# A change to a kernel

A Trainium2 kernel in raw Bass. Each change is traced through the code before it is run; then its result is given, and at the end why.

## The inputs

From the reference program:

~~~python
D_MODEL = 1024
BATCH = 1
SEQ = 256
DEPTH = 2
HY_WIDTH = 768
HY_EMB = 33
HY_FFN = 64
HY_FAST_DECAY_PCT = 0.3
HY_SLOW_DECAY_PCT = 1.5
HY_TARGET = 1e-2
HEAD_DIM = 64
ATT_GROUPS = ((128, 1), (512, 4), (2048, 16))
HEADS_PER_GROUP = 4
N_HEADS = HEADS_PER_GROUP * len(ATT_GROUPS)
ATT_WIDTH = N_HEADS * HEAD_DIM
ATT_OUT = HEADS_PER_GROUP * HEAD_DIM
ROPE_THETA = 10000.0
N_BRANCHES = 2
IN_SPLITS = (3 * HY_WIDTH, ATT_WIDTH, ATT_WIDTH, ATT_WIDTH, D_MODEL, D_MODEL)
IN_COLS = sum(IN_SPLITS)
N_EXPERTS = 16
N_GROUPS = 4
EXPERTS_PER_GROUP = N_EXPERTS // N_GROUPS
TOP_K = 2
D_EXPERT = 512
NORM_EPS = 1e-6
MASK_VALUE = -1e30
kernel_name = "hybrid_hyena_dilated_attn_grouped_moe_encoder"
_drawn_inputs = setup_inputs
def setup_inputs(seed: int = 0) -> dict:
    key = jax.random.key(seed)
    ks = iter(jax.random.split(key, 32))
    def nrm(shape, scale):
        return jax.random.normal(next(ks), shape, jnp.float32) * scale
    D, E, F = D_MODEL, N_EXPERTS, D_EXPERT
    C3 = 3 * HY_WIDTH
    return {
        "x": nrm((BATCH, SEQ, D), 1.0),
        "c": nrm((BATCH, D), 1.0),
        "norm1_g": 1.0 + nrm((DEPTH, D), 0.02),
        "norm2_g": 1.0 + nrm((DEPTH, D), 0.02),
        "w_ada": nrm((DEPTH, D, 6 * D), D ** -0.5),
        "b_ada": nrm((DEPTH, 6 * D), 0.02),
        "w_in": nrm((DEPTH, D, IN_COLS), D ** -0.5),
        "w_sc": nrm((DEPTH, 3, C3), 3 ** -0.5),
        "b_sc": nrm((DEPTH, C3), 0.02),
        "hf_w1": nrm((DEPTH, HY_EMB, HY_FFN), HY_EMB ** -0.5),
        "hf_b1": nrm((DEPTH, HY_FFN), 0.1),
        "hf_w2": nrm((DEPTH, HY_FFN, HY_FFN), HY_FFN ** -0.5),
        "hf_b2": nrm((DEPTH, HY_FFN), 0.1),
        "hf_w3": nrm((DEPTH, HY_FFN, HY_FFN), HY_FFN ** -0.5),
        "hf_b3": nrm((DEPTH, HY_FFN), 0.1),
        "hf_w4": nrm((DEPTH, HY_FFN, 2 * HY_WIDTH), 0.01),
        "hf_freq": 1.0 + nrm((DEPTH, HY_FFN), 0.01),
        "hy_bias": nrm((DEPTH, HY_WIDTH), 0.5),
        "w_br_h": nrm((DEPTH, HY_WIDTH, D), HY_WIDTH ** -0.5),
        "w_br_a": nrm((DEPTH, ATT_OUT, D), ATT_OUT ** -0.5),
        "w_out": nrm((DEPTH, D, D), D ** -0.5),
        "router_w": nrm((D, E), D ** -0.5),
        "router_bias": nrm((E,), 0.01),
        "moe_w1": nrm((DEPTH, E, D, F), D ** -0.5),
        "moe_w3": nrm((DEPTH, E, D, F), D ** -0.5),
        "moe_w2": nrm((DEPTH, E, F, D), F ** -0.5),
        "final_g": 1.0 + nrm((D,), 0.02),
    }
def setup_inputs(seed=0):
    import zlib
    import numpy as np
    out = dict(_drawn_inputs(seed))
    spreads = {}
    factors = {'hf_freq': 8.0, 'final_g': 2.796}
    for name, (base, spread) in spreads.items():
        noise = np.random.default_rng([zlib.crc32(name.encode()), seed]).standard_normal(out[name].shape)
        drawn = base * np.exp(spread * noise) if base else spread * noise
        out[name] = __import__('jax').numpy.asarray(drawn.astype(out[name].dtype))
    for name, factor in factors.items():
        out[name] = (out[name] * factor).astype(out[name].dtype)
    return out
~~~

## The kernel

This version passes the check below. Parts that the changes do not touch are left out, as marked.

~~~python
from collections import deque
from contextlib import ExitStack
import numpy as np
import concourse.bass as bass
from concourse import mybir
F32 = mybir.dt.float32
I32 = mybir.dt.int32
ALU = mybir.AluOpType
ACT = mybir.ActivationFunctionType
AX = mybir.AxisListType
P = 128
D = 1024
SEQ = 256
DEPTH = 2
NT = SEQ // P
ND = D // P
HY = 768
NH_CH = HY // P
NSC = 3 * NH_CH
EMB = 33
FFN = 64
HD = 64
HALF = HD // 2
GROUPS = 3
HPG = 4
# ... lines 26 to 30 left out
CLASS = SEQ // CLASSES
# ... lines 32 to 38 left out
NF = FE // P
EPS = 1e-6
# ... lines 41 to 51 left out
W = 512
# ... lines 53 to 55 left out
SCALE = HD ** -0.5
N_ADA = 6 * D // W
IN_A = 9
N_EARLY = 4
N_LATE = 10
# ... lines 61 to 67 stand in the diff
LAST = {(0, EXTRA): 3, (0, EXTRA + 1): 3, (0, EXTRA + 2): 1, (0, EXTRA + 3): 1, (1, EXTRA + 2): 3, (1, EXTRA + 3): 3}
C_ID = 0
# ... lines 70 to 93 left out
R_WSC = R_N1 + ND
R_BSC = R_WSC + 3 * NSC
# ... lines 96 to 169 left out
def trunk_kernel(nc, t, out):
    with ExitStack() as ctx:
        def sb(name, shape, dt=F32):
            return ctx.enter_context(nc.sbuf_tensor(name, shape, dt))
# ... lines 174 to 179 left out
        hT = sb("hT", [P, ND, SEQ])
# ... lines 181 to 189 left out
        hy = wide[:, 0:2 * 8 * W - D]
        g1b = wide[:, 2 * 8 * W - D:2 * 8 * W]
# ... lines 192 to 215 left out
        bT = sb("bT", [P, DEPTH, 6 * ND])
        b2 = sb("b2", [P, DEPTH, 2, ND])
        n2 = sb("n2", [P, DEPTH, ND])
        hvT = sb("hvT", [DEPTH * FFN, 4])
        modT = sb("modT", [P, 6 * ND])
        A1 = sb("A1", [P, ND])
        A2 = sb("A2", [P, ND])
# ... lines 223 to 229 stand in the diff
        shifted = stat[:, 4:8, :].rearrange("p a b -> p (a b)").rearrange("p (k e) -> p k e", k=ND)
        shift_sum, shift_logit = stat[:, 8, 0:NE], stat[:, 9, 0:NE]
        crow = stat[0:ND, 8:12, :].rearrange("k a b -> k (a b)")
        prob = hy[:, 0:UNITS * KEYS].rearrange("p (u n) -> p u n", u=UNITS)
        order_i = sb("order_i", [P, NE], I32)
        over_i = sb("over_i", [P, 1], I32)
        AREA = 6656
        area = sb("area", [P, AREA])
# ... lines 238 to 269 left out
        merged = region(NT * D).rearrange("p (t d) -> p t d", t=NT)
        mT = xn[:, :, :].rearrange("p t d -> p (t d)").rearrange("p (k n) -> p k n", k=ND)
        mtmp = region(W)
        keep1, keep5 = [area[:, AREA - 4 * W + b * HW:AREA - 4 * W + (b + 1) * HW] for b in range(2)]
        both16, both15 = mtmp[:, 0:HW], mtmp[:, HW:W]
        def chunks(a, n):
            return a.rearrange("p (k n) -> p k n", n=n)
        half_h, half_d = NH_CH // 2, ND // 2
        sums_x = [chunks(hy[:, at:at + half_h * P], P)
                  for at in (4 * HY, 4 * HY + half_h * P, 5 * HY + NH_CH * SEQ, 5 * HY + NH_CH * SEQ + half_h * P)]
        sums_h = [chunks(hy[:, 12 * W:13 * W], P), chunks(hy[:, 13 * W:14 * W], P),
                  chunks(area[:, AREA - W:AREA], P), chunks(hy[:, 10 * W:11 * W], P)]
# ... lines 282 to 287 stand in the diff
        selg = [region(NT * P).rearrange("p (t s) -> p t s", t=NT) for _ in range(2)]
        selh = region(NT * P).rearrange("p (t s) -> p t s", t=NT)
# ... lines 290 to 293 left out
        yS = region(D)
# ... lines 295 to 315 left out
        part = turned_in[:, ND * 32:].rearrange("p (t s) -> p t s", t=NT)
# ... lines 317 to 331 left out
        bank = [ctx.enter_context(nc.psum_tensor(f"bank{i}", [P, 512], F32)) for i in range(8)]
        ident = cst[:, C_ID:C_ID + P]
# ... lines 334 to 371 left out
        a_chain = sem("a_chain")
# ... lines 373 to 379 left out
        v_A1 = sem("v_A1")
# ... lines 381 to 390 left out
        p_tr = sem("p_tr")
# ... lines 392 to 417 left out
        p_sev = sem("p_sev")
        a_sev = sem("a_sev")
        v_sev = sem("v_sev")
        v_sum = sem("v_sum")
        v_mix = sem("v_mix")
        v_br = sem("v_br")
        p_mt = sem("p_mt")
        a_mt = sem("a_mt")
        p_wo = sem("p_wo")
        v_wo = sem("v_wo")
# ... lines 428 to 430 left out
        v_sse = sem("v_sse")
# ... lines 432 to 480 left out
        for L in range(DEPTH):
# ... lines 482 to 515 left out
        def slot(L, kind, b, half=None):
            space, u, value, _ = plan[L, kind, b, half]
            return space, slot_in[u], value
        def released(L, kind, b, half):
# ... lines 520 to 523 left out
            if kind == "in":
# ... lines 525 to 528 left out
                if b < IN_A:
                    return p_v, L * 3 + (1, 3)[b - 7]
                q = b - IN_A
                return (p_gate, L * 4 + 2 * q + 2) if q < 2 else (p_sev, (L * SEVEN + q) * 7 + 6)
            if kind == "brh":
                return p_sev, (L * SEVEN + b) * 7 + 6
# ... lines 535 to 545 stand in the diff
            return (acc_next if L or n >= N_LATE else acc_start)[n % 2]
        def rate_bank(l, n):
# ... lines 548 to 571 left out
        def _(sp):
            sp.dma_start(zpos[0:EMB, :], t["zpos"]).then_inc(s_mlp, 16)
            sp.dma_start(hw1[:, :, :], t["hf_w1"].rearrange("l k n -> k l n")).then_inc(s_mlp, 16)
            for n, name in ((0, "hf_b1"), (3, "hf_freq")):
                sp.dma_start(hrow[n:n + 1, :], t[name].rearrange("(a l) n -> a (l n)", a=1)).then_inc(s_mlp, 16)
            for n in range(2):
                sp.dma_start(rates[32 * n:32 * n + 1, :], t["decay"][n:n + 1, :]).then_inc(s_rates, 16)
            for L, kind, b, half in loads:
                _, u, _, olds = plan[L, kind, b, half]
                dst, landing, _ = slot(L, kind, b, half)
                for old in olds:
                    if old:
                        done, value = released(*old)
                        sp.wait_ge(done, value)
                    elif u == TABLE:
                        sp.wait_ge(p_sev, L * SEVEN * 7 + 1)
                    elif u == ROWS:
                        sp.wait_ge(p_br, L * 4 + 4)
# ... lines 590 to 598 stand in the diff
                    sp.dma_start(dst[:, 0:2 * D].rearrange("p (k f) -> p k f", f=D),
                                 t["w_br_a"][L, :, :].rearrange("(k p) f -> p k f", p=P)).then_inc(landing, 16)
                elif kind == "brh":
                    sp.dma_start(dst[:, 0:NH_CH * W].rearrange("p (k f) -> p k f", f=W),
                                 t["w_br_h"][L, :, b * W:(b + 1) * W].rearrange("(k p) f -> p k f", p=P))\
                      .then_inc(landing, 16)
                elif kind == "moe":
                    s, m, e = b
                    if (m, e, half) == (0, 0, 0) and s >= len(FIXED):
                        if s == len(FIXED):
                            sp.wait_ge(v_order, L + 1)
                            sp.sem_inc(s_settled, 1)
# ... lines 611 to 615 left out
                    part = slice(half * (NF if m == 2 else ND) // 2, (half + 1) * (NF if m == 2 else ND) // 2)
                    sp.dma_start(dst.rearrange("p (k f) -> p k f", f=D if m == 2 else FE),
                                 t[name][L, experts[e], :, :].rearrange(order, p=P)[:, part, :]).then_inc(landing, 16)
# ... lines 619 to 623 left out
            sp.wait_ge(a_chain, DEPTH * 4 + 2)
            sp.dma_start(out[0, 0:P, 0:W], xn[:, 0, 0:W]).then_inc(s_out, 16)
            sp.wait_ge(v_fin, 3)
            sp.dma_start(out[0, P:2 * P, 0:W], xn[:, 1, 0:W]).then_inc(s_out, 16)
            sp.wait_ge(s_out, 64)
        @block.gpsimd
        def _(pool):
# ... lines 631 to 644 left out
            for L in range(DEPTH):
# ... lines 646 to 656 left out
                for n, g in ((2, g1b), (5, g2b)):
                    pool.dma_start(g[:, :], t["b_ada"][L, n * D:(n + 1) * D].rearrange("(a n) -> a n", a=1)
                                   .to_broadcast([P, D])).then_inc(s_gbias, 16)
# ... lines 660 to 676 left out
            pool.dma_start(fing, t["final_g"].rearrange("(a n) -> a n", a=1).to_broadcast([P, D])).then_inc(s_fing, 16)
            pool.wait_ge(s_out, 64)
        @block.tensor
        def _(pe):
            def mm(dst, lhsT, rhs, start, stop):
                return pe.matmul(dst, lhsT, rhs, start=start, stop=stop, skip_group_check=True)
# ... lines 683 to 685 left out
            def keep_clock_short(b, n):
                for _ in range(n):
                    mm(bank[b][:, 0:P], ident, ident, True, True)
            for L in range(DEPTH):
# ... lines 690 to 693 left out
                def block_of(kind, b):
                    return landed(kind, b)[:, :].rearrange("p (k f) -> p k f", f=W)
                def ada_post(n, l=L):
                    pe.wait_ge(v_ada, l * N_ADA + n + 1)
                    part = acc(l, n)
                    if n // 2 in (2, 5):
# ... lines 700 to 704 left out
                        mm(bank[7 if n < N_LATE else 1][:, :], ones, part, True, True).then_inc(p_mod, 1)
                    elif n // 2 in (3, 4):
                        j = 32 * (n - 6)
                        mm(bank[6][j:j + 32, :], ones[:, 0:32], part, True, True).then_inc(p_mod, 1)
# ... lines 709 to 722 left out
                def transposes_to_h():
                    pe.wait_ge(v_xn, L + 1)
                    pe.wait_ge(a_xn1, L + 1)
                    for k in range(ND):
# ... lines 727 to 729 left out
                        if k % 2:
                            last.then_inc(p_tr, 1)
# ... lines 732 to 738 left out
                def taps(u, l):
# ... lines 740 to 750 left out
                    mm(dst, fh[l * FFN:(l + 1) * FFN, first:first + P], hw4(l, b, n), True, True).then_inc(p_kt, 1)
# ... lines 752 to 760 left out
                if L == 0:
                    pe.wait_ge(s_id, 16)
                    pe.wait_ge(s_mlp, 16 * N_MLP)
                    pe.transpose(bank[4][:, 0:4], hrow, ident[0:4, 0:4]).then_inc(p_rows, 1)
# ... lines 765 to 908 left out
                def scores(tt):
# ... lines 910 to 916 left out
                    for c in range(2):
                        part = slice((2 * tt + c) * CLASS, (2 * tt + c + 1) * CLASS)
# ... lines 919 to 933 left out
                def values(u):
                    tt, hh = u // HPG, u % HPG
                    pe.wait_ge(a_pt, L * UNITS + u + 1)
                    rows, cols = slice(hh % 2 * HD, hh % 2 * HD + HD), slice(hh * HD, (hh + 1) * HD)
# ... lines 938 to 961 left out
                for u in range(UNITS):
# ... lines 963 to 967 left out
                    if u == 5:
                        pe.wait_ge(v_sh, 2 * L + 2)
                        pe.wait_ge(v_mod, (L + 1) * 4)
# ... lines 971 to 981 stand in the diff
                        return lambda k: src[:, h * kc + k, tt * P:(tt + 1) * P]
                    def whole(h, c):
                        return lambda k: w[:, h * kc + k, c * HW:(c + 1) * HW]
                    def summed(j):
# ... lines 986 to 1018 stand in the diff
                        for k in range(ks):
                            last = mm(bank[(1, 4)[tt]][:, :], src[:, k, tt * P:(tt + 1) * P], w[:, k, o:o + W],
                                      k == 0, k == ks - 1)
                        last.then_inc(p_br, 1)
                for q in range(2):
                    wv = landed("brh", q)[:, 0:NH_CH * W].rearrange("p (k f) -> p k f", f=W)
                    seven(q, wv, x0T, sums_x, mixed_h, half_h)
# ... lines 1026 to 1037 left out
                for k in range(ND):
                    if k % 4 == 0:
                        pe.wait_ge(v_br, L * 8 + 6 + k // 2)
                    for tt in range(NT):
                        last = pe.transpose(bank[(5, 6, 7, 4)[k // 2]][:, (k % 2) * SEQ + tt * P:(k % 2) * SEQ + (tt + 1) * P],
# ... lines 1043 to 1058 stand in the diff
                            pe.wait_ge(v_ra, L + 1)
                            pe.wait_ge(v_xT, L * NT + tt + 1)
                        else:
                            pe.wait_ge(a_xT, L * NT + tt + 1)
                        for j in range(4):
                            k = 4 * r + j
                            last = mm(bank[tt][32 * j:32 * j + 32, 0:P], routerA[:, k, :], xT[:, tt, k, :],
# ... lines 1066 to 1085 stand in the diff
                    last = mm(bank[2][:, tt * NE:(tt + 1) * NE], part[:, tt, :], fold, True, True)
                last.then_inc(p_shift_lg, 1)
                keep_clock(3, 9)
                keep_clock_short(3, 3)
# ... lines 1090 to 1247 left out
        def _(sc):
# ... lines 1249 to 1257 left out
            for L in range(DEPTH):
                vT = vTs[L]
                def squares():
                    for tt in range(NT):
                        last = sc.activation(xn[:, tt, :], x[:, tt, :], ACT.Square, scale=D ** -0.5,
                                             accum_out=ss[:, tt:tt + 1])
                    last.then_inc(a_chain, 1)
                    sc.wait_ge(a_chain, L * 4 + 1)
                    sc.activation(rs[:, :], ss[:, :], ACT.Sqrt, bias=eps[:, :]).then_inc(a_sq, 1)
# ... lines 1267 to 1271 left out
                def decay(l):
                    sc.wait_ge(p_fil, 4 + l)
                    for b in range(2):
                        for lt in range(NT):
                            for n in range(2):
                                at = C_T + b * NT + lt
                                sc.activation(decays[l][:, b, lt, n * HW2:(n + 1) * HW2], rate_bank(l, n)[:, 0:HW2], ACT.Exp,
                                              scale=cst[:, at:at + 1]).then_inc(a_dec, 1)
# ... lines 1280 to 1287 left out
                else:
                    sc.wait_ge(v_ss, L)
                    sc.activation(rs[:, :], ss[:, :], ACT.Sqrt, bias=eps[:, :]).then_inc(a_sq, 1)
                sc.wait_ge(v_rs, L + 1)
                sc.activation(xn[:, 1, :], x[:, 1, :], ACT.Copy, scale=rs[:, 1:2]).then_inc(a_xn1, 1)
                for c in range(NSC):
# ... lines 1294 to 1296 left out
                    dst = x0T[:, c, :] if c < NH_CH else zvT[:, c - NH_CH, :] if c < 2 * NH_CH else tmp[:, 0:SEQ]
                    sc.activation(dst, bank[c % 4][:, 0:SEQ], ACT.Identity,
                                  bias=vT[:, R_BSC + c:R_BSC + c + 1],
                                  scale=vT[:, R_WSC + NSC + c:R_WSC + NSC + c + 1]).then_inc(a_u, 1)
# ... lines 1301 to 1307 left out
                def weigh(tt):
                    sc.wait_ge(v_s, L * NT + tt + 1)
                    for u in range(tt * HPG, (tt + 1) * HPG):
                        last = sc.activation(prob[:, u, :], prob[:, u, :], ACT.Exp, bias=stat[:, 2, u:u + 1],
                                             scale=SCALE, accum_out=stat[:, 1, u:u + 1])
                    last.then_inc(a_p, 1)
                def keep_values(n, dst, src):
                    sc.wait_ge(p_v, L * 3 + n + 1)
# ... lines 1316 to 1326 stand in the diff
                    n = L * SEVEN + i
# ... lines 1328 to 1334 stand in the diff
                    sc.activation(sg[:, q % 2, tt, :], bank[(7, 4)[tt]][:, :], ACT.Sigmoid).then_inc(a_gate, 1)
                sc.wait_ge(v_qk, (L + 1) * 6)
# ... lines 1337 to 1349 left out
                for c in range(2):
                    last = sc.activation(yatT[:, c, :].rearrange("p (j r) -> p r j", r=CLASSES),
# ... lines 1352 to 1358 stand in the diff
                for j in range(4):
# ... lines 1360 to 1372 stand in the diff
                      .then_inc(a_xT, 1)
# ... lines 1374 to 1389 stand in the diff
                for tt in range(NT):
                    last = sc.activation(xn[:, tt, :].rearrange("p (k m) -> p k m", k=ND),
                                         x[:, tt, :].rearrange("p (m k) -> p k m", k=ND), ACT.Copy,
                                         scale=rs[:, tt:tt + 1])
                last.then_inc(a_score_xn, 1)
                def rows_to_h():
                    for k in range(4):
                        last = sc.activation(hg[:, k, :], bank[2][:, k * P:(k + 1) * P], ACT.Identity,
                                             bias=modT[:, 3 * ND + k:3 * ND + k + 1], scale=A2[:, k:k + 1])
# ... lines 1399 to 1459 left out
                for tt in range(NT):
                    for h in range(2):
                        sc.wait_ge(v_acc, ((L + 1) * STEPS - 1) * 4 + 2 * tt + h + 1)
                        last = sc.activation(used[tt][h], x[:, tt, h * W:(h + 1) * W], ACT.Square, scale=D ** -0.5,
                                             accum_out=ssq[:, h, tt:tt + 1])
                last.then_inc(a_chain, 1)
            sc.wait_ge(v_ss, DEPTH)
            sc.activation(rs[:, :], ss[:, :], ACT.Sqrt, bias=eps[:, :]).then_inc(a_sq, 1)
            sc.wait_ge(v_fin, 1)
            sc.wait_ge(v_rs, DEPTH + 1)
            sc.activation(xn[:, 0, 0:W], x[:, 0, 0:W], ACT.Copy, scale=rs[:, 0:1]).then_inc(a_chain, 1)
# ... lines 1471 to 1475 left out
        def _(dv):
            dv.memset(eps[:, :], EPS).then_inc(v_layer, 1)
# ... lines 1478 to 1486 left out
            def link(ins):
                count[0] += 1
                ins.then_inc(v_chain, 1)
                dv.wait_ge(v_chain, count[0])
            for L in range(DEPTH):
# ... lines 1492 to 1497 left out
                def ada_part(n, k, l=L, kind="ada"):
# ... lines 1499 to 1508 left out
                    else:
                        dv.scalar_tensor_tensor(part, wk, c, part, ALU.mult, ALU.add).then_inc(v_ada, 1)
# ... lines 1511 to 1513 left out
                def ada_gate(n):
                    if n // 2 in (2, 5):
# ... lines 1516 to 1519 left out
                        dv.tensor_tensor(g[:, cols], bank[7 if n < N_LATE else 1][:, :], g[:, cols], ALU.add).then_inc(v_mod, 1)
                def norm():
                    if L:
                        dv.wait_ge(a_chain, L * 4 + 1)
                        dv.tensor_tensor(ss[:, :], ssq[:, 0, :], ssq[:, 1, :], ALU.add).then_inc(v_ss, 1)
# ... lines 1525 to 1532 left out
                def to_h():
                    for j in range(4):
                        dv.wait_ge(p_tr, L * 8 + j + 1)
# ... lines 1536 to 1549 left out
                def shift_and_scale(l):
# ... lines 1551 to 1553 left out
                    dv.scalar_tensor_tensor(A1[:, :], modT[:, ND:2 * ND], 1.0, vTs[l][:, R_N1:R_N1 + ND],
                                            ALU.add, ALU.mult).then_inc(v_A1, 1)
# ... lines 1556 to 1668 left out
                def conv_product(u):
# ... lines 1670 to 1675 left out
                    cols = slice(n * HW2, (n + 1) * HW2)
# ... lines 1677 to 1683 left out
                    dv.tensor_tensor(Ks[:, m, cols], ct[2], ct[3], ALU.add).then_inc(v_z, 1)
# ... lines 1685 to 1693 left out
                def softmax(tt):
                    part = slice(tt * HPG, (tt + 1) * HPG)
                    for hh in range(HPG):
# ... lines 1697 to 1699 left out
                        last = dv.tensor_tensor_reduce(out=prob[:, u, :], in0=bank[hh][:, 0:KEYS], in1=mask[:, tt, :],
                                                       scale=1.0, scalar=-3e38, op0=ALU.add, op1=ALU.max,
                                                       accum_out=stat[:, 0, u:u + 1])
                    link(last)
                    dv.tensor_scalar(stat[:, 2, part], stat[:, 0, part], -SCALE, None, ALU.mult).then_inc(v_s, 1)
# ... lines 1705 to 1739 left out
                    for k in range(ND):
                        next_part(n * ND + k)
# ... lines 1742 to 1748 stand in the diff
                    a11, a12, a21, a22 = (src[:, h, tt * P:(tt + 1) * P] for tt in range(NT) for h in (lo, hi))
# ... lines 1750 to 1756 stand in the diff
                    n = L * SEVEN + i
                    w, landing, value = slot(L, kind, b)
                    w = w[:, 0:2 * kc * W].rearrange("p (k f) -> p k f", f=W)
                    lo, hi = slice(0, kc), slice(kc, 2 * kc)
                    b11, b12, b21, b22 = (w[:, h, c * HW:(c + 1) * HW] for h in (lo, hi) for c in range(2))
                    if j == 0:
# ... lines 1763 to 1769 stand in the diff
                    dst, a, b = ((mixed[0], b12, b11), (mixed[1], b22, mixed[0]), (b12, b22, b12),
                                 (mixed[2], b21, mixed[1]))[j]
# ... lines 1772 to 1782 stand in the diff
                    cols = slice(i * W + c * HW, i * W + (c + 1) * HW)
                    return dv.tensor_tensor(merged[:, tt, cols], part, sg[:, i, tt, c * HW:(c + 1) * HW], ALU.mult)
                def quarter(i, j):
# ... lines 1786 to 1795 stand in the diff
                        else:
                            merge(i, 0, 0, bank[2][:, 0:HW])
                def block_in_seven(i, parts):
                    at = [parts[0]]
                    def fill(n):
                        for _ in range(min(n, parts[1] - at[0])):
# ... lines 1802 to 1833 left out
                for j in range(3):
                    mix(0, j)
                block_in_seven(0, (2 * ND, 2 * ND + 3))
# ... lines 1837 to 1843 stand in the diff
                        cols = slice((q % 2) * W, (q % 2 + 1) * W)
# ... lines 1845 to 1876 stand in the diff
                link(dv.scalar_tensor_tensor(rs[:, :], ss[:, :], 1.5, rs[:, :], ALU.add, ALU.mult))
                dv.wait_ge(p_shift_lg, 2 * L + 2)
                for tt in range(NT):
                    last = dv.scalar_tensor_tensor(rb[logit][:, tt, :], bank[2][:, tt * NE:(tt + 1) * NE],
                                                   rs[:, tt:tt + 1], shift_logit, ALU.mult, ALU.add)
# ... lines 1882 to 1938 left out
                def accumulate(s):
                    n = L * STEPS + s
                    k = 0
                    for tt in range(NT):
                        for h in range(2):
                            cols = slice(h * W, (h + 1) * W)
# ... lines 1945 to 1996 left out
                for s in range(STEPS):
# ... lines 1998 to 2019 left out
                    for h in range(2):
                        cols = slice(h * W, (h + 1) * W)
                        dv.wait_ge(p_down, n * 2 + h + 1)
                        dv.tensor_tensor(yS[:, cols], bank[6 + h][:, :], g2b[:, cols], ALU.mult).then_inc(v_yS, 1)
# ... lines 2024 to 2098 left out
~~~

## The check

Each version is built for the chip and then run in the instruction-level simulator with its race detector on. The run must end, and the outputs must be finite and agree with the reference within bounds. A version can fail by a data race, a semaphore race, a deadlock, NaN or inf, wrong values, a read of memory that it has not written, or a refusal by the build. The simulator fills memory that was never written with NaN and refuses most reads of bytes that still belong to an earlier tile.

## Change 1, to the kernel above

~~~diff
--- before.py
+++ after.py
@@ -61,7 +61,7 @@
 FILTER_C = 5
 TAPS_STEP, SPECTRA_STEP = 3, 5
 RING = 6
-SEVEN = 4
+SEVEN = 6
 HW = W // 2
 EXTRA = 2 * RING
 TABLE, TAIL, ROWS = EXTRA + 4, EXTRA + 5, EXTRA + 6
@@ -223,7 +223,7 @@
         ss = sb("ss", [P, NT])
         rs = sb("rs", [P, NT])
         eps = sb("eps", [P, 1])
-        ssq = sb("ssq", [P, 2, NT])
+        ssq = sb("ssq", [P, 4, NT])
         sse = sb("sse", [P, NT])
         stat = sb("stat", [P, 12, 32])
         hrow = stat[0:4, 4:8, :].rearrange("k a b -> k (a b)")
@@ -282,6 +282,9 @@
         mixed_h = [chunks(hy[:, b * HY:(b + 1) * HY], HW) for b in range(3)]
         mixed_d = [chunks(area[:, mtmp_end:mtmp_end + 2 * W], HW) for mtmp_end in (2 * D + W, 2 * D + 3 * W)]\
             + [chunks(hy[:, 8 * W:10 * W], HW)]
+        sums_m = [chunks(area[:, 2 * D + (1 + b) * W:2 * D + (2 + b) * W], P) for b in range(4)]
+        mixed_m = [chunks(hT[:, 4 * b:4 * b + 4, :].rearrange("p k n -> p (k n)"), HW) for b in range(2)]\
+            + [chunks(hy[:, 12 * W:14 * W], HW)]
         cut[0] = 0
         hg = hT[:, :, 0:P]
         sel = region(NT * P).rearrange("p (t s) -> p t s", t=NT)
@@ -535,11 +538,13 @@
             if kind == "bra":
                 return p_br, L * 4 + 4
             if kind == "out":
-                return p_wo, L * 4 + 2 * b + 2
+                return p_sev, (L * SEVEN + 4 + b) * 7 + 6
             s, m, _ = b
             if half == 0:
                 return p_half, (L * STEPS + s) * 3 + m + 1
             return (p_up, (L * STEPS + s) * 2 + 1 + m) if m < 2 else (p_down, (L * STEPS + s + 1) * 2)
+        def first_add(L, i):
+            return L * 18 + (4 * i if i < 4 else 12 + i)
         def acc(L, n):
             if N_EARLY <= n < N_LATE:
                 return acc_main[n % 2]
@@ -590,9 +595,9 @@
                     elif u == TAIL:
                         sp.wait_ge(v_sel, L * STEPS + 2)
                     elif u == EXTRA + 3:
-                        sp.wait_ge(v_wo, (L + 1) * 4)
+                        sp.wait_ge(v_wo, (L + 1) * 8)
                     elif u == EXTRA + 2:
-                        sp.wait_ge(p_sev, (L + 1) * SEVEN * 7)
+                        sp.wait_ge(p_sev, (L * SEVEN + 4) * 7)
                     elif u >= EXTRA:
                         sp.wait_ge(p_sev, (L * SEVEN + 2) * 7)
                 if kind == "bra":
@@ -971,11 +976,23 @@
                         mm(bank[1][:, 0:NE], ones, shift_sum, True, True).then_inc(p_shift_lg, 1)
                 if L + 1 < DEPTH:
                     ada_post(0, L + 1)
+                def turn_x(tt):
+                    pe.wait_ge(v_wo, L * 8 + 7 + tt)
+                    columns = x[:, tt, :].rearrange("p (m k) -> p k m", k=ND)
+                    for k in range(ND):
+                        last = pe.transpose(bank[4 + 2 * tt + k // 4][:, (k % 4) * P:(k % 4 + 1) * P],
+                                            columns[:, k, :], ident)
+                        if k % 4 == 3:
+                            last.then_inc(p_tr, 1)
                 def seven(i, w, src, sums, mixed, kc):
                     n = L * SEVEN + i
-                    X, Y, V = (bank[b][:, 0:HW] for b in (2, 3, 7))
-                    def product(dst, left, right, start):
+                    X, Y, V = (bank[b][:, 0:HW] for b in ((2, 3, 7) if i < 4 else ((0, 1, 2), (3, 0, 1))[i - 4]))
+                    added = first_add(L, i)
+                    sum0 = L * 12 + i // 2 * 4
+                    def product(dst, left, right, start, between=None):
                         for k in range(kc):
+                            if between and k == kc - 1:
+                                between(0)
                             last = mm(dst, left(k), right(k), start and k == 0, k == kc - 1)
                         last.then_inc(p_sev, 1)
                     def of(h, tt):
@@ -986,33 +1003,42 @@
                         return lambda k: sums[j][:, k, :]
                     def combined(j):
                         return lambda k: mixed[j][:, k, :]
-                    if i:
-                        pe.wait_ge(v_sev, n * 4 - 1)
-                    if i > 2:
+                    if 0 < i < 4:
+                        pe.wait_ge(v_sev, added - 1)
+                    if i == 3:
                         pe.wait_ge(a_gate, L * 12 + 5)
+                    if i == 4:
+                        pe.wait_ge(a_mt, L * 4 + 2)
                     product(X, of(0, 0), whole(0, 0), True)
-                    pe.wait_ge(v_sum, L * 8 + i // 2 * 4 + 1)
+                    if i == 5:
+                        pe.wait_ge(v_wo, L * 8 + 1)
+                    pe.wait_ge(v_sum, sum0 + 1)
                     pe.wait_ge(v_mix, n * 4 + 1)
                     product(Y, summed(0), combined(0), True)
-                    if i:
-                        pe.wait_ge(v_sev, n * 4)
-                    else:
+                    if i == 0:
                         pe.wait_ge(a_gate, L * 12 + 3)
-                    pe.wait_ge(v_sum, L * 8 + i // 2 * 4 + 2)
+                    elif i < 4:
+                        pe.wait_ge(v_sev, added)
+                    elif i == 5:
+                        pe.wait_ge(v_wo, L * 8 + 3)
+                    pe.wait_ge(v_sum, sum0 + 2)
                     pe.wait_ge(v_mix, n * 4 + 2)
                     product(V, summed(1), combined(1), True)
                     pe.wait_ge(a_sev, n * 2 + 1)
                     product(X, of(1, 0), whole(1, 0), False)
-                    pe.wait_ge(v_sum, L * 8 + i // 2 * 4 + 3)
+                    pe.wait_ge(v_sum, sum0 + 3)
                     pe.wait_ge(v_mix, n * 4 + 3)
-                    pe.wait_ge(v_sev, n * 4 + 1)
+                    pe.wait_ge(v_sev, added + 1)
                     product(V, summed(2), whole(0, 1), False)
-                    pe.wait_ge(v_sum, L * 8 + i // 2 * 4 + 4)
+                    pe.wait_ge(v_sum, sum0 + 4)
                     pe.wait_ge(a_sev, n * 2 + 2)
                     product(Y, summed(3), whole(1, 1), False)
                     pe.wait_ge(v_mix, n * 4 + 4)
-                    pe.wait_ge(v_sev, n * 4 + 2)
-                    product(V, of(1, 1), combined(2), False)
+                    if i < 4:
+                        pe.wait_ge(v_sev, added + 2)
+                    else:
+                        pe.wait_ge(v_wo, L * 8 + (i - 4) * 4 + 2)
+                    product(V, of(1, 1), combined(2), False, turn_x if i == 5 else None)
                 def branch(q, w, src, ks, o):
                     for tt in range(NT):
                         pe.wait_ge(v_br, L * 8 + 2 * q + tt - 1)
@@ -1043,16 +1069,6 @@
                                             merged[:, tt, k * P:(k + 1) * P], ident)
                     if k % 2:
                         last.then_inc(p_mt, 1)
-                if L + 1 < DEPTH:
-                    pe.wait_ge(v_A1, L + 2)
-                def turn_x(tt):
-                    pe.wait_ge(v_wo, L * 4 + NT + tt + 1)
-                    columns = x[:, tt, :].rearrange("p (m k) -> p k m", k=ND)
-                    for k in range(ND):
-                        last = pe.transpose(bank[4 + 2 * tt + k // 4][:, (k % 4) * P:(k % 4 + 1) * P],
-                                            columns[:, k, :], ident)
-                        if k % 4 == 3:
-                            last.then_inc(p_tr, 1)
                 def route(tt):
                     for r in range(2):
                         if r == 0:
@@ -1066,20 +1082,10 @@
                                       r == 0, r == 1)
                     last.then_inc(p_part, 1)
                 for n in range(2):
-                    w = block_of("out", n)
-                    for tt in range(NT):
-                        for k in range(ND):
-                            if n == 0 and tt == 0 and k % 2 == 0:
-                                pe.wait_ge(a_mt, L * 4 + k // 2 + 1)
-                            if n == 1 and tt == 1 and k == ND // 2:
-                                turn_x(0)
-                            last = mm(bank[2 * n + tt][:, :], mT[:, k, tt * P:(tt + 1) * P], w[:, k, :],
-                                      k == 0, k == ND - 1)
-                        last.then_inc(p_wo, 1)
+                    seven(4 + n, block_of("out", n), mT, sums_m, mixed_m, half_d)
+                keep_clock_short(2, 3)
+                turn_x(1)
                 route(0)
-                keep_clock_short(1, 4)
-                turn_x(1)
-                keep_clock_short(1, 2)
                 route(1)
                 for tt in range(NT):
                     pe.wait_ge(a_part, L * NT + tt + 1)
@@ -1316,11 +1322,13 @@
                     sc.activation(dst.rearrange("p a n -> p (a n)"), src[:, :], ACT.Copy).then_inc(a_v, 1)
                 def keep_products(i):
                     n = L * SEVEN + i
-                    if i:
-                        sc.wait_ge(v_br, L * 8 + 2 * min(i, 2))
-                    if i > 2:
+                    if i in (1, 2):
+                        sc.wait_ge(v_br, L * 8 + 2 * i)
+                    if i == 3:
                         sc.wait_ge(a_gate, L * 12 + 8)
-                    for j, (kept, b) in enumerate(((keep1, 2), (keep5, 3))):
+                    if i == 5:
+                        sc.wait_ge(v_wo, L * 8 + 4)
+                    for j, (kept, b) in enumerate(zip((keep1, keep5), ((2, 3), (0, 1), (3, 0))[max(0, i - 3)])):
                         sc.wait_ge(p_sev, n * 7 + j + 1)
                         sc.activation(kept, bank[b][:, 0:HW], ACT.Copy).then_inc(a_sev, 1)
                 def open_quarters(i):
@@ -1328,7 +1336,7 @@
                     sc.wait_ge(p_sev, n * 7 + 4)
                     sc.activation(sg[:, i % 2, 0, 0:HW], bank[2][:, 0:HW], ACT.Sigmoid).then_inc(a_gate, 1)
                     for j, (src, tt, c) in enumerate(((both15, 1, 1), (both16, 0, 1), (keep1, 1, 0))):
-                        sc.wait_ge(v_sev, n * 4 + 2 + j)
+                        sc.wait_ge(v_sev, first_add(L, i) + 2 + j)
                         sc.activation(sg[:, i % 2, tt, c * HW:(c + 1) * HW], src, ACT.Sigmoid).then_inc(a_gate, 1)
                 def open_gate(q, tt):
                     sc.wait_ge(p_gate, L * 4 + 2 * q + tt + 1)
@@ -1352,7 +1360,7 @@
                                          bank[6][:, c * SEQ:(c + 1) * SEQ].rearrange("p (r j) -> p r j", r=CLASSES),
                                          ACT.Copy)
                 last.then_inc(a_yat, 1)
-                for i in range(SEVEN):
+                for i in range(4):
                     keep_products(i)
                     if i >= 2:
                         open_quarters(i)
@@ -1360,13 +1368,15 @@
                     sc.wait_ge(p_mt, L * 4 + j + 1)
                     sc.activation(mT[:, 2 * j:2 * j + 2, :].rearrange("p k n -> p (k n)"), bank[(5, 6, 7, 4)[j]][:, :], ACT.Copy)\
                       .then_inc(a_mt, 1)
-                def square_part(n, tt):
-                    sc.wait_ge(v_wo, L * 4 + 2 * n + tt + 1)
-                    return sc.activation(merged[:, tt, n * W:(n + 1) * W], x[:, tt, n * W:(n + 1) * W], ACT.Square,
-                                         scale=D ** -0.5, accum_out=ssq[:, n, tt:tt + 1])
+                def square_part(n, j):
+                    tt, c = ((0, 0), (1, 1), (0, 1), (1, 0))[j]
+                    cols = slice((2 * n + c) * HW, (2 * n + c + 1) * HW)
+                    sc.wait_ge(v_wo, L * 8 + 4 * n + j + 1)
+                    return sc.activation(merged[:, tt, cols], x[:, tt, cols], ACT.Square, scale=D ** -0.5,
+                                         accum_out=ssq[:, 2 * n + j // 2, tt:tt + 1])
                 def root(tt):
                     sc.wait_ge(a_chain, L * 4 + 3 + tt)
-                    return sc.activation(rs[:, tt:tt + 1], ssq[:, 1, tt:tt + 1], ACT.Sqrt, bias=sse[:, tt:tt + 1])
+                    return sc.activation(rs[:, tt:tt + 1], ssq[:, 3, tt:tt + 1], ACT.Sqrt, bias=sse[:, tt:tt + 1])
                 def keep_xT(tt):
                     sc.wait_ge(p_tr, L * 8 + 4 + 2 * tt + 2)
                     sc.activation(xT[:, tt, 4:ND, :].rearrange("p k s -> p (k s)"), bank[5 + 2 * tt][:, :], ACT.Copy)\
@@ -1374,16 +1384,22 @@
                 def keep_part(tt):
                     sc.wait_ge(p_part, L * NT + tt + 1)
                     sc.activation(part[:, tt, :], bank[tt][:, 0:P], ACT.Copy).then_inc(a_part, 1)
-                square_part(0, 0)
-                square_part(0, 1).then_inc(a_chain, 1)
-                square_part(1, 0).then_inc(a_chain, 1)
-                sc.wait_ge(v_sse, L + 1)
+                keep_products(4)
+                for j in range(2):
+                    square_part(0, j)
+                for j in (2, 3):
+                    square_part(0, j)
+                keep_products(5)
+                square_part(1, 0)
+                square_part(1, 1).then_inc(a_chain, 1)
+                square_part(1, 2).then_inc(a_chain, 1)
+                sc.wait_ge(v_sse, 2 * L + 2)
                 root(0)
                 keep_xT(0)
-                keep_part(0)
-                square_part(1, 1).then_inc(a_chain, 1)
+                square_part(1, 3).then_inc(a_chain, 1)
                 root(1).then_inc(a_sq, 1)
                 keep_xT(1)
+                keep_part(0)
                 keep_part(1)
                 sc.wait_ge(v_lg_oh, 2 * L + 1)
                 sc.activation(rt[score], rt[logit], ACT.Sigmoid).then_inc(a_score_xn, 1)
@@ -1742,7 +1758,9 @@
                 def operands(i):
                     if i < 2:
                         return x0T, sums_x, mixed_h, half_h, "brh", i
-                    return hT, sums_h, mixed_d, half_d, "in", IN_A + i
+                    if i < 4:
+                        return hT, sums_h, mixed_d, half_d, "in", IN_A + i
+                    return mT, sums_m, mixed_m, half_d, "out", i - 4
                 def sum_of(i, j):
                     src, sums, _, kc, _, _ = operands(i)
                     lo, hi = slice(0, kc), slice(kc, 2 * kc)
@@ -1750,7 +1768,7 @@
                     a, b, op = ((a21, a22, ALU.add), (sums[0], a11, ALU.subtract), (a11, a21, ALU.subtract),
                                 (a12, sums[1], ALU.subtract))[j]
                     if j in (1, 3):
-                        dv.wait_ge(v_sum, L * 8 + i // 2 * 4 + j)
+                        dv.wait_ge(v_sum, L * 12 + i // 2 * 4 + j)
                     dv.tensor_tensor(sums[j], a, b, op).then_inc(v_sum, 1)
                 def mix(i, j):
                     _, _, mixed, kc, kind, b = operands(i)
@@ -1763,7 +1781,9 @@
                         dv.wait_ge(landing, value)
                     else:
                         dv.wait_ge(v_mix, n * 4 + j)
-                    if i and j < 2:
+                    if i == 4 and j == 0:
+                        dv.wait_ge(p_sev, n * 7)
+                    elif i and j < 2:
                         dv.wait_ge(p_sev, (n - 1) * 7 + 2 + j)
                     if i and j == 3:
                         dv.wait_ge(p_sev, n * 7)
@@ -1772,11 +1792,12 @@
                     dv.tensor_tensor(dst, a, b, ALU.subtract).then_inc(v_mix, 1)
                 def first_sums(i):
                     n = L * SEVEN + i
-                    if i > 2:
+                    if i == 3:
                         dv.wait_ge(a_gate, L * 12 + 7)
                     dv.wait_ge(a_sev, n * 2 + 1)
                     dv.wait_ge(p_sev, n * 7 + 3)
-                    dv.tensor_tensor(both16, bank[7][:, 0:HW], keep1, ALU.add).then_inc(v_sev, 1)
+                    dv.tensor_tensor(both16, bank[(7, 2, 1)[max(0, i - 3)]][:, 0:HW], keep1, ALU.add)\
+                      .then_inc(v_sev, 1)
                     dv.wait_ge(a_sev, n * 2 + 2)
                     link(dv.tensor_tensor(both15, keep1, keep5, ALU.add))
                 def merge(i, tt, c, part):
@@ -1786,10 +1807,10 @@
                     n = L * SEVEN + i
                     dst, b, tt, c = ((both15, 7, 1, 1), (both16, 3, 0, 1), (keep1, 7, 1, 0))[j]
                     dv.wait_ge(p_sev, n * 7 + 5 + j)
-                    dv.wait_ge(v_sev, n * 4 + 1)
+                    dv.wait_ge(v_sev, first_add(L, i) + 1)
                     dv.tensor_tensor(dst, bank[b][:, 0:HW], dst, ALU.add).then_inc(v_sev, 1)
                     if i < 2:
-                        dv.wait_ge(v_sev, n * 4 + 2 + j)
+                        dv.wait_ge(v_sev, first_add(L, i) + 2 + j)
                         last = merge(i, tt, c, dst)
                         if j:
                             last.then_inc(v_br, 1)
@@ -1837,7 +1858,7 @@
                 block_in_seven(1, (2 * ND + 3, 2 * ND + 5))
                 block_in_seven(2, (2 * ND + 5, 3 * ND + 1))
                 block_in_seven(3, (3 * ND + 1, 4 * ND))
-                for q in (2, 3):
+                def add_to_merged(q):
                     for tt in range(NT):
                         dv.wait_ge(a_gate, L * 12 + 11 + (q - 2 and tt))
                         dv.wait_ge(p_br, L * 4 + 2 * (q - 2) + tt + 1)
@@ -1845,32 +1866,68 @@
                         link(dv.tensor_tensor(mtmp, bank[(1, 4)[tt]][:, :], sg[:, q % 2, tt, :], ALU.mult))
                         dv.tensor_tensor(merged[:, tt, cols], merged[:, tt, cols], mtmp, ALU.add).then_inc(v_br, 1)
                         dv.wait_ge(v_br, L * 8 + 2 * q + tt + 1)
+                def gated_cols(n, c):
+                    return g1b[:, (2 * n + c) * HW:(2 * n + c + 1) * HW]
+                def with_x(n):
+                    parts = ((both16, 0, 1), (both15, 1, 1), (keep1, 1, 0))
+                    for dst, tt, c in parts:
+                        last = dv.tensor_tensor(dst, dst, gated_cols(n, c), ALU.mult)
+                    link(last)
+                    for dst, tt, c in parts:
+                        last = dv.tensor_tensor(dst, dst, x[:, tt, (2 * n + c) * HW:(2 * n + c + 1) * HW], ALU.add)
+                    link(last)
+                def add_to_x(n, j):
+                    m, b, tt, c, part = ((4, (0, 3)[n], 0, 0, None), (5, (2, 1)[n], 1, 1, both15),
+                                         (6, (1, 0)[n], 0, 1, both16), (7, (2, 1)[n], 1, 0, keep1))[j]
+                    cols = slice((2 * n + c) * HW, (2 * n + c + 1) * HW)
+                    dv.wait_ge(p_sev, (L * SEVEN + 4 + n) * 7 + m)
+                    link(dv.tensor_tensor(keep5, bank[b][:, 0:HW], gated_cols(n, c), ALU.mult))
+                    dv.tensor_tensor(x[:, tt, cols], part if j else x[:, tt, cols], keep5, ALU.add).then_inc(v_wo, 1)
+                    dv.wait_ge(v_wo, L * 8 + 4 * n + j + 1)
+                mix(4, 0)
+                add_to_merged(2)
+                add_to_merged(3)
+                mix(4, 1)
+                dv.wait_ge(a_mt, L * 4 + 4)
+                sum_of(4, 0)
+                sum_of(4, 1)
+                mix(4, 2)
+                sum_of(4, 2)
+                first_sums(4)
+                sum_of(4, 3)
+                with_x(0)
+                add_to_x(0, 0)
+                mix(4, 3)
+                add_to_x(0, 1)
+                mix(5, 0)
+                mix(5, 1)
+                add_to_x(0, 2)
+                mix(5, 2)
+                add_to_x(0, 3)
                 if L + 1 < DEPTH:
                     shift_and_scale(L + 1)
                 link(dv.memset(routerA, 0.0))
                 dv.tensor_tensor(routerA[:, :, 0:NE], router[:, :, :],
                                  A2[:, :].unsqueeze(2).to_broadcast([P, ND, NE]), ALU.mult).then_inc(v_ra, 1)
-                def add_to_x(n, tt):
-                    dv.wait_ge(p_wo, L * 4 + 2 * n + tt + 1)
-                    cols = slice(n * W, (n + 1) * W)
-                    link(dv.tensor_tensor(mtmp, bank[2 * n + tt][:, :], g1b[:, cols], ALU.mult))
-                    dv.tensor_tensor(x[:, tt, cols], x[:, tt, cols], mtmp, ALU.add).then_inc(v_wo, 1)
-                    dv.wait_ge(v_wo, L * 4 + 2 * n + tt + 1)
+                mix(5, 3)
+                first_sums(5)
+                with_x(1)
+                for j in range(3):
+                    add_to_x(1, j)
+                dv.wait_ge(a_chain, L * 4 + 2)
+                dv.scalar_tensor_tensor(sse[:, :], ssq[:, 0, :], EPS, ssq[:, 1, :], ALU.add, ALU.add).then_inc(v_sse, 1)
+                dv.wait_ge(v_sse, 2 * L + 1)
+                dv.tensor_tensor(sse[:, :], sse[:, :], ssq[:, 2, :], ALU.add).then_inc(v_sse, 1)
+                add_to_x(1, 3)
                 def keep_xT(tt):
                     dv.wait_ge(p_tr, L * 8 + 4 + 2 * tt + 1)
                     dv.tensor_copy(xT[:, tt, 0:4, :].rearrange("p k s -> p (k s)"), bank[4 + 2 * tt][:, :])\
                       .then_inc(v_xT, 1)
-                add_to_x(0, 0)
-                add_to_x(0, 1)
-                dv.wait_ge(a_chain, L * 4 + 2)
-                dv.tensor_scalar(sse[:, :], ssq[:, 0, :], EPS, None, ALU.add).then_inc(v_sse, 1)
-                add_to_x(1, 0)
                 keep_xT(0)
-                add_to_x(1, 1)
                 keep_xT(1)
-                dv.wait_ge(v_sse, L + 1)
+                dv.wait_ge(v_sse, 2 * L + 2)
                 dv.wait_ge(a_sq, L * 2 + 2)
-                dv.tensor_tensor(ss[:, :], ssq[:, 1, :], sse[:, :], ALU.add)
+                dv.tensor_tensor(ss[:, :], ssq[:, 3, :], sse[:, :], ALU.add)
                 link(dv.reciprocal(rs[:, :], rs[:, :]))
                 link(dv.scalar_tensor_tensor(ss[:, :], ss[:, :], -0.5, rs[:, :], ALU.mult, ALU.mult))
                 link(dv.tensor_tensor(ss[:, :], ss[:, :], rs[:, :], ALU.mult))
~~~

### Trace

1. Diff order.
   - `SEVEN` 4→6: stride of `p_sev`, `a_sev`, `v_mix`.
   - `ssq` grows to four rows.
   - `sums_m` = area[2560:4608]; `mixed_m` = the two halves of `hT` plus hy[12W:14W].
   - `released("out")` uses `p_sev`; `first_add` gives the `v_sev` offsets; SP waits on EXTRA+2 and EXTRA+3 are restated.
   - PE: `turn_x` moves up; `seven` takes i=4,5 on banks (0,1,2) and (3,0,1); `pe.wait_ge(v_A1, L + 2)` goes; the plain `out` matmuls and `p_wo` go; clock keepers are reordered.
   - ACT: `keep_products(4)`, `keep_products(5)`, half-width squares, reordered evacuations.
   - DVE: `operands`, `mix`, `first_sums`, `with_x`, new `add_to_x`; `shift_and_scale(L + 1)` now follows `add_to_x(0, 3)`; `sse` has two steps.

2. Counts. `v_sev`: i<4 give 4 each, i=4,5 give 1 each, so 18 per layer. `first_add(L,4)`=18L+16, `first_add(L,5)`=18L+17, and layer 1, i=0 starts at 18. `v_sum` has 12 per layer, with `sum0` = 0, 4, 8 for the pairs. `v_wo` has 8 per layer. `p_sev` has 42 per layer, `a_sev` 12, `v_mix` 24. All agree with their waits.

3. Products of i=4: X bank 0 (1st, 4th), Y bank 1 (2nd, 6th), V bank 2 (3rd, 5th, 7th). `add_to_x` takes m=4,5,6,7 on banks 0,2,1,2, as it should. For i=5 the banks are 3,1,0,1 in that order, matching X=3, Y=0, V=1. `keep_products` takes (0,1) then (3,0); `first_sums` takes 2 then 1. The indices hold.

4. Could i=5 overwrite banks of i=4? Y into bank 0 waits `v_wo` 8L+1 (X read). V into bank 1 waits 8L+3 (Y read by j=2). The last V product of i=4 waits 8L+2, and that of i=5 waits 8L+6. These lines close it.

5. Buffers. `sums_m` overlies `mixed_d[0:2]`, last read by seven 3; `sum_of(4,0)` follows `a_mt` 4L+4, which follows PE transposes issued after seven 3, and matmuls complete in order. `mix(4,0)` writes `hT` after `p_sev` (6L+4)*7, past seven 3. `mix(5,0)` waits for product 2 of seven 4, `mix(5,1)` for product 3, `mix(5,3)` for all seven. hy[12W:14W] lies in the half of `wide` that also holds `g1b`; if that is EXTRA+3, its load waits for all eight `v_wo`. The slot map is left out.

6. Does `keep5` collide as scratch? ACT's `keep_products(5)` waits `v_wo` 8L+4, which the fourth `add_to_x(0,·)` gives. `link` and the waits for `v_wo` order the DVE uses. Closed.

7. Deadlock. DVE at `add_to_x(0,1)` needs product 5, which needs `v_sum`+3, `v_mix`+3, `v_sev`+1: all issued earlier. Product 7 needs `mix(4,3)` and `v_wo`+2, also earlier. For i=5, `first_sums(5)` needs `a_sev`, which needs `v_wo`+4; done before. `turn_x(0)` needs `v_wo` 8L+7, given by j=2 after product 6, and sits inside product 7. `add_to_x(1,3)` follows `a_chain` 4L+2, which ACT gives after `v_wo` 8L+6. No cycle.

8. Squares: row 2 of `ssq` gets n=1, j=0,1; row 3 gets j=2 (tt 0) and j=3 (tt 1). `root` reads row 3 with `sse` = rows 0+1+2+EPS. Consistent.

9. The removed `pe.wait_ge(v_A1, L + 2)`. What did it protect? `v_A1` is raised by the `A1` write in `shift_and_scale`, which reads `modT[:, ND:2*ND]`. Those columns and the shift columns before them come from `ada_post(0..3, L + 1)`, so `shift_and_scale` presumably takes them from PSUM in its three lines left out (1551-1553).

10. Which bank holds them? In the old program the wait stood after the mt transposes, which fill all of banks 5,6,7,4 before `shift_and_scale` is known to have run; so not 4 to 7. `ada_post(0, L + 1)` is issued before the sevens, which use 2, 3, 7; branches fill 1 and 4. Bank 0 is the one left unused in between, and the old first `out` matmul, directly behind the wait, wrote bank[2*0+0] = bank 0. The ada branch itself (709-722) is left out, so this is an inference, but the printed uses leave little else.

11. Layer 0, new order. PE `seven(4)` writes X into bank 0 after `a_mt` 2 with `start` true. DVE reaches `shift_and_scale(1)` only after `add_to_x(0,3)`, thus after X was overwritten. Next, the first Y product of `seven(5)` writes bank 0 after `v_wo` 1, `v_sum` 9 and `v_mix` 21, all given before `shift_and_scale`. Does anything order that product against the DVE read? `add_to_x(0,3)` waits only for seven 4's seventh product; PE does not wait on `v_A1`; the next tie is `v_sev` at `first_sums(5)`, too late for this product. PE writing and DVE reading bank 0 are unordered. The Trainium skill's PSUM page makes a TensorE write and a VectorE read of one bank and quadrant at once a collision, whichever columns.

12. Would another bank in 0..3 save it? Bank 3 is hit by X of `seven(5)`, with no wait on `shift_and_scale`; bank 1 by its V product, with no DVE wait later than `v_wo` 3. Bank 2 would only give overwritten values. Each is struck before or during the read.

13. Late banks: `keep_clock_short(2, 3)` comes after `v_wo` 6, so bank 2 is read out. `route(0)` on bank 0 follows `v_wo` 8. Clean.

14. Weighing: the seven-product arithmetic, counts and buffers close. The removed `v_A1` wait leaves the layer 1 shift and scale sums unguarded, most likely in bank 0. The forecast is an unordered PE write against the DVE read, with wrong values as the runner-up. The doubt is in the lines left out.

Verdict before the run: it fails with a data race (chance of passing: 35 in 100).

### Result

The version failed with a data race.

~~~text
RaceCondition: Single-core race (core 0)
WRITE(ring2) without proper synchronization with prior op READ(ring2) which is DVE instruction #417, but this WRITE is only synchronized with DVE instructions through #408. The current op is SDMA packets on HWDGE queue of SP (qSPDynamicHW) engines 0,1,2,3,4,5,6,7,8,9,10,11,12,13,14,15 (#53 on engine 0).
Prior Instruction I-7909 : DVE TensorTensor wait:S[p_sev]>=28 out=[dt.float32@wide_set+6144:[[10241, 128], [1, 1024]]] in=[dt.float32@ring2_set+2048:[[4096, 128], [512, 4], [1, 256]], dt.float32@hT_set+1024:[[2048, 128], [1, 1024]]] op=AluOpType.subtract  update:S[v_mix]++1
Current Instruction I-147 :  SP DMACopy wait:S[p_sev]>=34 out=[dt.float32@ring2_set+2048:[[4096, 128], [1, 2048]]] in=[dt.float32@in_moe_w1_dram_set+7340032:[[4096, 128], [1, 2048]]] queue=qSPDynamicHW mode=Copy oob_is_err=True cce_op=AluOpType.bypass single_packet=False ant_dge_precooked=True  update:S[slot_in5]+=16
~~~

## Trying a fix

The current line is the SP load of MoE weights into ring2, released at p_sev>=34. The prior line is DVE #417, waiting for p_sev>=28: `mix(4, 3)` of layer 0, reading `b21` of out block 0. `released("out")` gives (0*6+4+0)*7+6 = 34, the sixth product, `summed(3)` by `whole(1, 1)`. That product waits for the fourth sum, not the fourth mix. DVE issues `sum_of(4, 3)`, six operations of `with_x(0)`, two of `add_to_x(0, 0)`, then `mix(4, 3)`: nine steps, from #408 to #417. The changed release line is at fault for this order. A repair must count a product ordered after that read; the seventh waits for `v_mix` at n*4+4. Raising the release keeps the DVE order. Block 1 has `mix(5, 3)` before `first_sums(5)`, and the same line moves it too.

~~~diff
--- before.py
+++ after.py
@@ -539,5 +539,5 @@
                 return p_br, L * 4 + 4
             if kind == "out":
-                return p_sev, (L * SEVEN + 4 + b) * 7 + 6
+                return p_sev, (L * SEVEN + 4 + b) * 7 + 7
             s, m, _ = b
             if half == 0:
~~~

The seventh product waits for all four mixes and follows the sixth in TensorE order, so p_sev>=35 covers both the DVE and TensorE reads of ring2. Block 1 gets 42, the count that seven 5 ends on. Neither product needs the loads held back, so a deadlock is unlikely. The main risk is a hidden fault: the removed `v_A1` wait may matter if the left-out lines read columns that the new products write. That keeps the chance moderate. Chance of passing: 62 in 100.

The patched version failed with a data race.

~~~text
PsumBankConflict: PSUM bank conflict (core 0): DVE READ(bank0) and the earlier PE WRITE(bank0) both use PSUM bank 0, partitions 0-31, and nothing orders them: the earlier instruction is PE instruction #1128 and engine DVE is only synchronized with PE instructions through #1120. Two engines may not access one 2048-byte PSUM bank within the same 32-partition quadrant at the same time, reads included and whether or not their bytes overlap (here partitions 0-127 on PE and 0-127 on DVE): the bank is one single-ported RAM per partition and the hardware does not arbitrate. On trn2 the NEFF runs to completion and NRT reports TRAINIUM_NC_ERROR_TYPE_PSUM_COLLISION (NRT_EXEC_COMPLETED_WITH_ERR, code 1004), a colliding read can return corrupted data and a colliding Activation or DVE write is mostly dropped; measured for every pairing of a PE write, an Activation read or write and a DVE read or write in one block, clean across quadrants and across banks. Order the two with a semaphore wait, or put them on different banks. (neuron-cc's scheduler fences such pairs, in a pass concourse does not run;
~~~

### A second try, on top of the first

The ring2 race no longer shows; another fault it hid now does. The message, cut at its end, gives an unordered DVE read of bank 0, PE #1128, and DVE knowledge through #1120. If #1120 ends the seventh product of seven 4, the bank 3 product takes four matmuls and the bank 0 product of `seven(5)` ends at #1128. The DVE read is then likely in left-out lines of `shift_and_scale(1)`, which the change put behind `add_to_x(0, 3)` while deleting PE's `v_A1` wait, as steps 9 to 11 argue. A repair must complete that read before any new product enters banks 0 to 3. Restoring the wait alone before seven 4 would deadlock, since the DVE call follows that seven's products. So the call returns directly behind `add_to_merged(3)`, and the PE wait stands before both output sevens.

~~~diff
--- before.py
+++ after.py
@@ -1082,4 +1082,6 @@
                                       r == 0, r == 1)
                     last.then_inc(p_part, 1)
+                if L + 1 < DEPTH:
+                    pe.wait_ge(v_A1, L + 2)
                 for n in range(2):
                     seven(4 + n, block_of("out", n), mT, sums_m, mixed_m, half_d)
@@ -1888,4 +1890,6 @@
                 add_to_merged(2)
                 add_to_merged(3)
+                if L + 1 < DEPTH:
+                    shift_and_scale(L + 1)
                 mix(4, 1)
                 dv.wait_ge(a_mt, L * 4 + 4)
@@ -1905,6 +1909,4 @@
                 mix(5, 2)
                 add_to_x(0, 3)
-                if L + 1 < DEPTH:
-                    shift_and_scale(L + 1)
                 link(dv.memset(routerA, 0.0))
                 dv.tensor_tensor(routerA[:, :, 0:NE], router[:, :, :],
~~~

DVE now reads the modulation sums before raising `v_A1`, and TensorE passes that count before its first write to bank 0, so neither overwriting nor a bank conflict remains there. The call needs nothing from seven 4, and both lines regain their order in the passing kernel, so no wait cycle is expected. `v_A1` keeps its count. A further conflict in squares, scratch or left-out lines remains the main doubt. Chance of passing: 80 in 100.

The patched version passed the check.

The run passes, which confirms the two repairs together; the patched version was not run on a chip. The patch cures both faults and gives up the overlap of `shift_and_scale(L + 1)` with the output products. For block 1, `+ 7` orders more than needed. "before any new product enters banks 0 to 3" is too wide: the read needs bank 0 free. That the read stands in `shift_and_scale(L + 1)` is inferred from left-out lines and from the run that passed. The first try's "must count a product" is also too strict: a second wait by SP, for `v_mix` at n*4+4, would order the DVE read as well.

## Why change 1 failed

Ring slot: a DMA may overwrite only once it is synchronized with the last engine read, by the first message. Before the change the plain `out` matmuls were the readers of block 0, and `p_wo` at L*4 + 2 counted both groups of them. The seven-product form adds DVE readers. The Trainium skill's overview has engines synchronizing only through semaphores, so a chip may read expert weights there (not run).

Bank 0: by the second message, two engines that use one bank and quadrant need an order between them, whichever bytes they touch. Before the change `pe.wait_ge(v_A1, L + 2)` held the output matmuls until `shift_and_scale(L + 1)` had raised `v_A1`.

The trace in hindsight. Right outcome, but the first message names ring2, not bank 0. Step 1 listed `released("out")`, yet its value was never set against `mix(4, 3)`.

Step 2, "All agree with their waits", is false: release 34 needs `v_mix` only to n*4+3; the fourth is awaited by product 7, at 35. Step 14, "counts and buffers close", is false for the same slot.

Steps 9 to 11 rest on left-out lines, but they were right about a second fault: once the slot was mended, the run reported the unordered accesses to bank 0. Whether the first product of `seven(4)` also destroyed the values, as step 11 holds, no run shows.

To carry over. When a release is restated as a product count, list every reader of that slot, DVE mixes included, and check that the counted product is ordered after every one of them, by its own wait or by an earlier one in the same queue. When a wait is deleted, find the read it guarded and show what orders that read now.
